# A change to a kernel

A Trainium2 kernel in raw Bass. Each change is traced through the code before it is run; then its result is given, and at the end why.

## The inputs

From the reference program:

~~~python
D_MODEL = 1024
BATCH = 1
SEQ = 256
DEPTH = 2
ROPE_THETA = 10000.0
NORM_EPS = 1e-6
NEG_INF = -1e30
TINY = 1e-30
D_FF = 2816
Q_BLOCK = 128
MLA_HEADS = 8
MLA_NOPE = 64
MLA_ROPE = 32
MLA_V = 64
MLA_Q_LORA = 256
MLA_KV_LORA = 128
GLA_HEADS = 4
GLA_DK = 64
GLA_DV = 128
GLA_GATE_RANK = 16
GLA_GATE_TAU = 16.0
GLA_CHUNK = 64
NSA_HEADS = 16
NSA_KV_GROUPS = 4
NSA_HEAD_DIM = 64
NSA_CMP_LEN = 32
NSA_CMP_STRIDE = 16
NSA_CMP_HIDDEN = 128
NSA_SEL_LEN = 64
NSA_TOP_N = 16
NSA_WINDOW = 512
NSA_Q_BLOCK = 64
NSA_FORCE_SCORE = 1e4
HY_SPLITS = (MLA_Q_LORA, MLA_KV_LORA, MLA_ROPE, GLA_HEADS * GLA_DK, GLA_HEADS * GLA_DK,
             GLA_HEADS * GLA_DV, GLA_GATE_RANK, GLA_HEADS * GLA_DV)
HY_IN = sum(HY_SPLITS)
HY_OUT = MLA_HEADS * MLA_V + GLA_HEADS * GLA_DV
NSA_KV_WIDTH = NSA_KV_GROUPS * NSA_HEAD_DIM
NSA_SPLITS = (NSA_HEADS * NSA_HEAD_DIM,) + (NSA_KV_WIDTH,) * 6 + (NSA_HEADS * 3,)
NSA_IN = sum(NSA_SPLITS)
NSA_OUT = NSA_HEADS * NSA_HEAD_DIM
H_NA = 4
def setup_inputs(seed=0):
    out = dict(first_inputs(seed))
    for name, value in second_inputs(seed + 1).items():
        if name != "x":
            out[name + "_2"] = value
    return out
def setup_inputs(seed=0):
    import zlib
    import numpy as np
    out = dict(_drawn_inputs(seed))
    spreads = {}
    factors = {'mla_q_norm': 8.0,
     'mla_kv_norm': 5.238,
     'gla_out_norm': 5.513,
     'nsa_pos_k': 8.0,
     'q_norm_g_2': 5.713,
     'k_norm_g_2': 5.696,
     'norm2_g_2': 3.517,
     'conv_b_2': 5.088,
     'rpb_2': 4.168}
    for name, (base, spread) in spreads.items():
        noise = np.random.default_rng([zlib.crc32(name.encode()), seed]).standard_normal(out[name].shape)
        drawn = base * np.exp(spread * noise) if base else spread * noise
        out[name] = jnp.asarray(drawn.astype(out[name].dtype))
    for name, factor in factors.items():
        out[name] = (out[name] * factor).astype(out[name].dtype)
    return out
~~~

## The kernel

This version passes the check below. Parts that the changes do not touch are left out, as marked.

~~~python
from contextlib import ExitStack
import numpy as np
import concourse.bass as bass
from concourse import mybir
F32 = mybir.dt.float32
F32R = mybir.dt.float32r
BF16 = mybir.dt.bfloat16
I32 = mybir.dt.int32
ALU = mybir.AluOpType
ACT = mybir.ActivationFunctionType
X_AXIS = mybir.AxisListType.X
P = 128
S = 256
NT = S // P
D = 1024
KD = D // P
D_FF = 2816
STEPS = D_FF // 256
EPS = 1e-6
# ... lines 20 to 23 left out
NSPLIT = 3
HY_CQ, HY_CKV, HY_KR, HY_GQ, HY_GK, HY_GV, HY_GA, HY_GR, HY_IN = 0, 256, 384, 416, 672, 928, 1440, 1456, 1968
MLA_H, MLA_NOPE, MLA_ROPE, MLA_QK = 8, 64, 32, 96
GLA_H, GLA_DV, GLA_C, GLA_R = 4, 128, 64, 16
NS_Q, NS_KC, NS_VC, NS_KS, NS_VS, NS_KW, NS_VW, NS_G, NS_IN = 0, 1024, 1280, 1536, 1792, 2048, 2304, 2560, 2608
# ... lines 29 to 42 stand in the diff
                  ("ffn1", FFN_UNITS), ("ffn2", FFN_UNITS), ("nsa_in", 11), ("mix1", OUT_UNITS),
                  ("ffn3", FFN_UNITS), ("sec_in0", 10), ("mix2", OUT_UNITS), ("ffn4", FFN_UNITS),
                  ("sec_in1", 10), ("mix3", OUT_UNITS), ("ffn5", FFN_UNITS)]:
    U[_name] = _at
    _at += _n
N_UNITS = _at
TURN = {n: q for q, n in enumerate(["n0", "n1", "m0", "n2", "n3", "n4", "m1", "n5",
# ... lines 50 to 58 left out
PROJ0 = {"hy": 0, "nsa": 8, "sec0": 19, "sec1": 29}
# ... lines 60 to 68 left out
G_NORM, G_OUT, G_Q, G_KV, N_GAIN = 0, 80, 96, 98, 99
def shape_constants():
# ... lines 71 to 86 left out
    col = GRID - 1 - p % GRID
    c0 = np.clip(col - 8, 0, GRID - 16)
    kc = np.arange(GRID)
# ... lines 90 to 101 left out
    for k, f in (("cos", 0), ("sin", 1)):
        one = tables(t, 500000.0, 16)[f]
# ... lines 104 to 107 left out
def build(nc, stream, consts, gains, conv, x, positions, pos_rows, cmp_w1, cmp_w2, final_gain, gla_gain,
          gla_a2, gla_ba, q_gain2, k_gain2, rpb2, out):
    ctx = ExitStack()
    with ctx:
        def sb(name, shape, dt=F32):
            return ctx.enter_context(nc.sbuf_tensor(name, shape, dt))
        def sem(name):
            return ctx.enter_context(nc.semaphore(name))
        bank = [ctx.enter_context(nc.psum_tensor(f"bank{i}", [P, 512], F32)) for i in range(8)]
# ... lines 117 to 119 left out
        X = sb("X", [P, NT, D])
        xt_hi = sb("xt_hi", [P, KD, S], F32R)
        xt_lo = sb("xt_lo", [P, KD, S], F32R)
        proj = sb("proj", [P, NT, NS_IN])
        work = sb("work", [P, 2 * 2048])
        QT = sb("QT", [P, 16 * S])
        KT = sb("KT", [P, 12 * S])
# ... lines 127 to 131 left out
        gcol = sb("gcol", [P, N_GAIN])
        ccol = sb("ccol", [P, 2, 4, 22])
        ident_b = sb("ident_b", [P, P], BF16)
        causal_b = sb("causal_b", [P, P], BF16)
        head_gain = sb("head_gain", [P, 2, 6, 64])
# ... lines 137 to 140 left out
        pos_i = sb("pos_i", [P, 3], I32)
# ... lines 142 to 148 left out
        ss = sb("ss", [P, 56])
        ms = sb("ms", [P, 56])
        rstd = sb("rstd", [P, 56])
# ... lines 152 to 156 left out
        def const(name):
            return cst[:, C[name][0]:C[name][1]]
        ident = const("ident")
        xn = work[:, 0:2048].rearrange("p (t d) -> p t d", t=NT)
        na_bias = work[:, 2048:4096].rearrange("p (t h s) -> p t h s", t=NT, h=4)
        act_g = QT[:, 0:1024].rearrange("p (b n) -> p b n", b=2)
        h_f = QT[:, 1024:1536]
        conv_y = QT[:, 1536:2560].rearrange("p (b n) -> p b n", b=2)
        qT = QT[:, :].rearrange("p (h s) -> p h s", s=S)
        kT = KT[:, :].rearrange("p (h s) -> p h s", s=S)
# ... lines 167 to 173 stand in the diff
        xt_ps, xth, xtl = sem("xt_ps"), sem("xth"), sem("xtl")
        actg_done, mul_done, hh_done, hl_done = sem("actg_done"), sem("mul_done"), sem("hh_done"), sem("hl_done")
        cv_mid, cv_left, cv_done = sem("cv_mid"), sem("cv_left"), sem("cv_done")
        pj_evac = sem("pj_evac")
        ft_ready_d, ft_ready_p = sem("ft_ready_d"), sem("ft_ready_p")
        ft_ps, ft_a, ft_d = sem("ft_ps"), sem("ft_a"), sem("ft_d")
        s_done, nm_done, exp_done, t_done = sem("s_done"), sem("nm_done"), sem("exp_done"), sem("t_done")
        pt_evac, pv_done, o_done = sem("pt_evac"), sem("pv_done"), sem("o_done")
        mix_ready = sem("mix_ready")
        dve_own, act_own, pool_own = sem("dve_own"), sem("act_own"), sem("pool_own")
        const_ready, rope_arg, rope_tab = sem("const_ready"), sem("rope_arg"), sem("rope_tab")
        mla_sq, mla_ms, mla_rs, mla_cn, mla_tp, mla_ch, mla_cl, mla_q, mla_kv, mla_up = (
            sem("mla_" + n) for n in ("sq", "ms", "rs", "cn", "tp", "ch", "cl", "q", "kv", "up"))
        g_tp, g_ev, g_evd, g_z, g_ln, g_la, g_b, g_bt, g_d, g_e, g_qk, g_a, g_am, g_kt, g_kd, g_kv, g_st, g_o, \
            g_ms, g_rs, g_sr = (sem("g_" + n) for n in (
                "tp", "ev", "evd", "z", "ln", "la", "b", "bt", "d", "e", "qk", "a", "am", "kt", "kd", "kv", "st",
                "o", "ms", "rs", "sr"))
        c_w, c_dup, c_tp, c_m, c_h, c_b, c_hid, c_kc, c_kr, c_kt, c_kcT, c_s, c_sc, c_e, c_p, c_pt, c_pe, c_pv, \
            c_gate = (sem("c_" + n) for n in (
# ... lines 193 to 199 stand in the diff
        def ffn_unit(f, kind, s):
            u0 = U[f"ffn{f}"]
            if kind == "d":
                return u0 + (FFN_UNITS - 1 if s == STEPS - 1 else 3 * s + 4)
            g = u0 if s == 0 else u0 + 3 * s - 1
            return g if kind == "g" else g + 1
        def ffn_steps(eng, f, triple):
            triple(f, 0, None)
            triple(f, 1, None)
            with eng.Fori(0, 4) as i:
# ... lines 210 to 237 left out
        def ft_groups(stage):
            if stage == "mla":
                gs = [([(lambda t, h=h: work[:, 2048 + t * 1024 + h * 128:2048 + t * 1024 + h * 128 + 64])
                        for h in (2 * g, 2 * g + 1)], 64, [kT[0:64, 2 * g:2 * g + 2, :]]) for g in range(4)]
                gs.append(([lambda t: proj[:, t, HY_KR - 64:HY_KR + 32]], 96, None))
                gs += [([(lambda t, h=h: work[:, t * 768 + h * 96:t * 768 + h * 96 + 96])
                         for h in (2 * g, 2 * g + 1)], 96, [qT[0:96, 2 * g:2 * g + 2, :]]) for g in range(4)]
                return gs
            if stage == "nsa":
                src = [NS_Q + 64 * h for h in range(16)] + [NS_KS + 64 * g for g in range(4)] + \
# ... lines 248 to 257 stand in the diff
            return 0.125 if stage == "nsa" and g < NS_H // 2 else 1.0
        def ncols(job, qt):
            return P if job["causal"] and qt == 0 else S
# ... lines 261 to 266 left out
        def q_(i):
            return QT[:, i * 512:(i + 1) * 512]
# ... lines 269 to 283 left out
        def rotate(eng, lnk, x1, x2, cos, sin, t1, t2):
            lnk(eng.tensor_tensor(t1, x1, sin, ALU.mult))
            lnk(eng.tensor_tensor(t2, x2, sin, ALU.mult))
            lnk(eng.tensor_tensor(x1, x1, cos, ALU.mult))
            lnk(eng.tensor_tensor(x2, x2, cos, ALU.mult))
            lnk(eng.tensor_tensor(x1, x1, t2, ALU.subtract))
            lnk(eng.tensor_tensor(x2, x2, t1, ALU.add))
        def rope_heads(eng, lnk, view, off, half, cos_t, sin_t, tmp):
            n = view.shape[1]
            x1 = view[:, :, off:off + half]
            x2 = view[:, :, off + half:off + 2 * half]
            cos = cos_t.unsqueeze(1).to_broadcast([P, n, half])
            sin = sin_t.unsqueeze(1).to_broadcast([P, n, half])
# ... lines 297 to 319 stand in the diff
                sp.dma_start(raw[:, j, :], stream[u]).then_inc(raw_in[j], 16)
            for j in range(NRAW):
# ... lines 322 to 334 left out
        def _(pe):
# ... lines 336 to 343 left out
            def norm(n):
                pe.wait_ge(xn0, n + 1)
                pe.wait_ge(xn1, n + 1)
                xt_transposes(f"n{n}", xn)
# ... lines 348 to 361 left out
            def project(stage, u0, blocks, turn):
                p0 = PROJ0[stage]
                for c, width in enumerate(blocks):
                    if c >= 4:
                        pe.wait_ge(pj_evac, p0 + c - 3)
                    token_major(u0 + c, stage, width, bank[c % 4], turn if c == 0 else None)
            def mix_out(m):
                u0 = U[f"mix{m}"]
# ... lines 370 to 424 left out
            def ffn(f):
                ffn_steps(pe, f, triple)
                ffn_down(f, STEPS - 1, None)
            def feature_major(stage):
# ... lines 429 to 434 stand in the diff
                        else:
                            pe.wait_ge(ft_d, d0 + (g - 4) // 2 + 1)
                    for n, src in enumerate(srcs):
                        for t in range(NT):
                            ins = pe.transpose(bank[g % 4][0:rows, (2 * n + t) * P:(2 * n + t + 1) * P], src(t), ident)
                    ins.then_inc(ft_ps, 1)
            def attention(stage):
                jobs, j0 = heads[stage], JOB0[stage]
                def scores(i):
# ... lines 444 to 448 left out
                    if stage[:3] == "sec" and i == 12:
                        pe.wait_ge(na_ready, int(stage[3]) + 1)
# ... lines 451 to 470 left out
                def values(i):
                    if i < 0:
                        return
                    pe.wait_ge(pt_evac, j0 + i + 1)
                    g = i // 4
                    if i % 4 == 0 and g >= 2:
                        pe.wait_ge(o_done, j0 // 4 + g - 1)
                    job = jobs[i]
                    for qt in range(NT):
                        blocks = [(n, kt) for n, (q, kt) in enumerate(pt_blocks(job)) if q == qt]
                        for m, (n, kt) in enumerate(blocks):
                            at = qt * 256 + (i % 4) * 64
                            ins = pe.matmul(bank[4 + g % 2][:, at:at + 64], pts_of(i % 2, n * P, (n + 1) * P),
                                            job["v"](kt), start=(m == 0), stop=(m == len(blocks) - 1))
                    ins.then_inc(pv_done, 1)
# ... lines 486 to 491 left out
            def wait_ft(stage):
                pe.wait_ge(ft_a, FT_A0[stage] + (FT_GROUPS[stage] + 1) // 2)
                pe.wait_ge(ft_d, FT_D0[stage] + FT_GROUPS[stage] // 2)
            def gla():
                pe.wait_ge(pj_evac, 8)
# ... lines 497 to 518 left out
                for t in range(NT):
                    for h in range(GLA_H):
                        r = slice(64 * (h % 2), 64 * (h % 2) + 64)
                        c = (h // 2) * S + t * P
                        at = (2 * t + h // 2) * P
# ... lines 524 to 556 left out
            def mla():
# ... lines 558 to 592 left out
                pe.wait_ge(ft_ready_d, 1)
                pe.wait_ge(ft_ready_p, 1)
# ... lines 595 to 619 left out
            def compressed_attention():
# ... lines 621 to 637 left out
                for t in range(NT):
                    for h in range(NS_H):
                        g, j = h // 4, h % 4
                        r = slice(32 * g, 32 * g + 32)
                        at = (t * 4 + j) * 64
# ... lines 643 to 662 left out
            pe.wait_ge(ft_ready_d, 2)
            pe.wait_ge(ft_ready_p, 2)
# ... lines 665 to 670 left out
            xt_transposes("m1", O)
            mix_out(1)
            norm(5)
            ffn(3)
# ... lines 675 to 682 stand in the diff
                pe.wait_ge(mix_ready, 3 + l)
                xt_transposes(f"m{2 + l}", O)
                mix_out(2 + l)
                norm(7 + 2 * l)
                ffn(4 + l)
        @block.scalar
        def _(act):
            own = [0]
            def link(ins):
                own[0] += 1
                ins.then_inc(act_own, 1)
                act.wait_ge(act_own, own[0])
            def split(u, i=None):
                if u >= N_UNITS:
                    return
                sl = u % NSPLIT
                act.wait_ge(raw_in[sl], on(16 * (u // NRAW + 1), 32, i))
# ... lines 700 to 706 stand in the diff
                        act.wait_ge(x_in, 16)
# ... lines 708 to 713 stand in the diff
            def evac_xt(name, g0):
                q = TURN[name]
                for k in range(KD):
                    act.wait_ge(xt_ps, 4 * q + k // 2 + 1)
# ... lines 718 to 729 stand in the diff
                    split(u)
            def triple(f, s, i):
                par = s % 2
                split(ffn_unit(f, "g", s) + NSPLIT, i)
                split(ffn_unit(f, "u", s) + NSPLIT, i)
# ... lines 735 to 750 left out
            def ffn(f):
                ffn_steps(act, f, triple)
                split(ffn_unit(f, "d", STEPS - 1) + NSPLIT)
            def feature_major(stage):
                a0, g0 = FT_A0[stage], FT_A0[stage] + FT_D0[stage]
                for g, (srcs, rows, dst) in enumerate(ft_groups(stage)):
# ... lines 757 to 759 left out
                    if dst is None:
                        src = bank[g % 4][64:96, 0:S]
# ... lines 762 to 764 left out
                    else:
                        src = bank[g % 4][0:rows, :].rearrange("p (h s) -> p h s", h=2)
                        act.activation(dst[0], src, ACT.Copy, scale=ft_scale(stage, g)).then_inc(ft_a, 1)
            def attention(stage):
                jobs, j0 = heads[stage], JOB0[stage]
                for i, job in enumerate(jobs):
# ... lines 771 to 775 left out
                    for qt in range(NT):
                        n = ncols(job, qt)
                        act.activation(p_of(i % 2, qt, 0, n), bank[i % 2][:, qt * S:qt * S + n], ACT.Exp,
                                       bias=negmax[:, i % 4, qt:qt + 1],
# ... lines 780 to 786 stand in the diff
                             (head_gain[:, :, 0:3, :], q_gain2.rearrange("l r d -> (l r d)").partition_broadcast(P)
                              .rearrange("p (l r d) -> p l r d", l=2, r=3)),
# ... lines 789 to 803 stand in the diff
            act.activation(gla_q, bank[0][:, :], ACT.Copy, scale=0.125).then_inc(g_ev, 1)
            act.wait_ge(g_tp, 3)
            act.wait_ge(g_evd, 1)
# ... lines 807 to 822 left out
            for n, (c, w) in enumerate(((HY_CQ, 256), (HY_CKV, 128))):
                for t in range(NT):
                    act.activation(prob[:, 0:w], proj[:, t, c:c + w], ACT.Square,
                                   accum_out=ss[:, 8 + 2 * n + t:9 + 2 * n + t]).then_inc(mla_sq, 1)
                    act.wait_ge(mla_sq, 2 * n + t + 1)
            for k in range(3):
                act.wait_ge(mla_tp, 1 if k < 2 else 2)
                src = bank[0][:, k * S:(k + 1) * S] if k < 2 else bank[1][:, 0:S]
                act.activation(xt_hi[:, k, :], src, ACT.Copy, scale=gcol[:, G_Q + k:G_Q + k + 1]).then_inc(mla_ch, 1)
            split(U["uq"] + NSPLIT)
            act.wait_ge(unit_used, U["uq"] + 1)
# ... lines 834 to 850 left out
            act.wait_ge(pj_evac, PROJ0["nsa"] + len(NSA_BLOCKS))
            act.activation(gate[:, :, :], proj[:, :, NS_G:NS_G + 48], ACT.Sigmoid).then_inc(c_gate, 1)
            for m, b in enumerate((4, 5)):
                act.wait_ge(c_b, m + 1)
                dst = hid[m].rearrange("p (g n) -> p g n", g=4)[:, :, 0:NCMP]
                src = bank[b][:, 0:60].rearrange("p (g n) -> p g n", g=4)
                act.activation(dst, src, ACT.Silu, bias=small[:, 0, m:m + 1]).then_inc(c_hid, 1)
# ... lines 858 to 861 left out
            evac_xt("m1", None)
            mix_out(1)
            norm(5)
            ffn(3)
            for t in range(NT):
                act.wait_ge(x_upd, 4 * 6 - 2 + 2 * t)
# ... lines 868 to 879 stand in the diff
                for t in range(NT):
                    for n, (c, w) in enumerate(((0, 256), (256, 384), (640, 384))):
                        act.activation(work[:, t * 1024 + c:t * 1024 + c + w], O[:, t, c:c + w], ACT.Square,
                                       accum_out=ss[:, 2 * n + t:2 * n + t + 1]).then_inc(e_m, 1)
                evac_xt(f"m{2 + l}", G_OUT + 8 * l)
                mix_out(2 + l)
                norm(7 + 2 * l)
                ffn(4 + l)
        @block.vector
        def _(dve):
            own = [0]
            def link(ins):
                own[0] += 1
                ins.then_inc(dve_own, 1)
                dve.wait_ge(dve_own, own[0])
            def split(u, i=None):
                if u >= N_UNITS:
                    return
                sl = u % NSPLIT
                dve.wait_ge(hi_done, on(u + 1, 6, i))
                dve.tensor_tensor(w_lo[:, sl, :], raw[:, sl, :], w_hi[:, sl, :].bitcast(F32),
                                  ALU.subtract).then_inc(lo_done, 1)
            def mean_squares(r, lo, n, scale):
                return dve.tensor_scalar(ms[:, lo:lo + n], ss[:, lo:lo + n], scale, EPS, ALU.mult, ALU.add)
            def norm(n):
                r = rms_turn(n)
                dve.wait_ge(sq_done, 2 * (r + 1))
                mean_squares(r, 0, 2, 1.0 / D).then_inc(ms_done, 1)
                dve.wait_ge(rstd_done, r + 1)
                dve.tensor_scalar(xn[:, 0, :], X[:, 0, :], rstd[:, 0:1], None, ALU.mult).then_inc(xn0, 1)
                lo_xt(f"n{n}", G_NORM + 8 * n)
            def lo_xt(name, g0):
                q = TURN[name]
                for k in range(KD):
                    dve.wait_ge(xth, 8 * q + 2 * (k // 2) + 2)
                    src = bank[4 + k // 2][:, (k % 2) * S:(k % 2 + 1) * S]
                    hi = xt_hi[:, k, :].bitcast(F32)
                    if g0 is None:
                        ins = dve.tensor_tensor(xt_lo[:, k, :], src, hi, ALU.subtract)
                    else:
# ... lines 920 to 928 stand in the diff
                    dst = X[:, t, half * 512:(half + 1) * 512]
                    dve.scalar_tensor_tensor(dst, bank[first_bank + j][:, :], scale, dst, ALU.mult, ALU.add).then_inc(x_upd, 1)
            def mix_out(m):
                u0 = U[f"mix{m}"]
                for c in range(OUT_UNITS):
                    if c == OUT_UNITS - 1:
                        dve.wait_ge(unit_used, u0 + OUT_UNITS)
                        update_x(1.0, 0)
                    split(u0 + c + NSPLIT)
            def triple(f, s, i):
# ... lines 939 to 941 left out
                if f >= 4:
                    l = f - 4
                    for j in range(2):
                        y, g = conv_y[:, par, j * S:(j + 1) * S], bank[2 * par][:, j * S:(j + 1) * S]
                        dve.wait_ge(cv_mid, on(2 * (l * STEPS + s) + 2, 4, i))
                        dve.scalar_tensor_tensor(y[:, 1:S], g[:, 0:S - 1], tap(l, 0, s, j, i), y[:, 1:S], ALU.mult,
                                                 ALU.add).then_inc(cv_left, 1)
# ... lines 949 to 963 left out
            def ffn(f):
                ffn_steps(dve, f, triple)
                dve.wait_ge(unit_used, U[f"ffn{f}"] + FFN_UNITS)
                update_x(0.5 if f < 4 else 1.0, 4)
                split(ffn_unit(f, "d", STEPS - 1) + NSPLIT)
            def feature_major(stage):
                d0, g0 = FT_D0[stage], FT_A0[stage] + FT_D0[stage]
                for g, (srcs, rows, dst) in enumerate(ft_groups(stage)):
# ... lines 972 to 974 left out
                    src = bank[g % 4][0:rows, :].rearrange("p (h s) -> p h s", h=2)
                    dve.tensor_scalar(dst[0], src, ft_scale(stage, g), None, ALU.mult).then_inc(ft_d, 1)
# ... lines 977 to 1017 left out
            def nsa_out(g, gp, pv):
# ... lines 1019 to 1021 left out
                r = rsum[:, gp, :, :].unsqueeze(3).to_broadcast([P, 2, 4, 64])
                t_ = work[:, 0:512].rearrange("p (t h d) -> p t h d", t=2, h=4)
                link(dve.tensor_tensor(t_, pv, r, ALU.mult))
                dst = O[:, :, h0 * 64:h0 * 64 + 256].rearrange("p t (h d) -> p t h d", h=4)
                dve.tensor_tensor(dst, dst, t_, ALU.add).then_inc(o_done, 1)
                dve.wait_ge(o_done, JOB0["nsa"] // 4 + g + 1)
# ... lines 1028 to 1033 stand in the diff
            fr = const("freq")
            for j in range(3):
                link(dve.tensor_scalar(ang[:, j, :], fr, pos_f[:, j:j + 1], None, ALU.mult))
            TWO_PI = 2 * np.pi
            C1 = 6.28125
            C2 = float(np.float32(np.round((TWO_PI - C1) * 2 ** 20) / 2 ** 20))
            C3 = float(np.float32(TWO_PI - C1 - C2))
            MAGIC = 1.5 * 2 ** 23
            def reduced(dst, shift):
                k = rsin[:, :, :]
                link(dve.tensor_scalar(k, ang[:, :, :], float(1 / TWO_PI), 0.25 * shift, ALU.mult, ALU.add))
                link(dve.tensor_scalar(k, k, MAGIC, MAGIC, ALU.add, ALU.subtract))
                link(dve.scalar_tensor_tensor(dst, k, -C1, ang[:, :, :], ALU.mult, ALU.add))
                link(dve.scalar_tensor_tensor(dst, k, -C2, dst, ALU.mult, ALU.add))
                link(dve.scalar_tensor_tensor(dst, k, -C3, dst, ALU.mult, ALU.add))
                if shift:
                    link(dve.tensor_scalar(dst, dst, float(np.pi / 2), None, ALU.add))
# ... lines 1051 to 1060 stand in the diff
            dve.wait_ge(pj_evac, 8)
            dve.memset(gla_aT[0:32, :], 1.0).then_inc(g_evd, 1)
            dve.memset(gla_qz, 0.0).then_inc(g_evd, 1)
# ... lines 1064 to 1069 left out
            last = b4[:, :, :, 63:64].to_broadcast([P, 2, 4, 64])
            dve.tensor_tensor(chunks(gla_d), b4, last, ALU.subtract).then_inc(g_d, 1)
# ... lines 1072 to 1123 left out
            for n, (c, w) in enumerate(((HY_CQ, 256), (HY_CKV, 128))):
                for t in range(NT):
                    v = proj[:, t, c:c + w]
                    dve.tensor_scalar(v, v, rstd[:, 8 + 2 * n + t:9 + 2 * n + t], None, ALU.mult).then_inc(mla_cn, 1)
            for k in range(3):
                dve.wait_ge(mla_ch, 2 if k < 2 else 3)
                src = bank[0][:, k * S:(k + 1) * S] if k < 2 else bank[1][:, 0:S]
# ... lines 1131 to 1133 left out
            dve.wait_ge(unit_used, U["ukv"] + 1)
# ... lines 1135 to 1144 left out
            dve.sem_inc(ft_ready_d, 1)
# ... lines 1146 to 1148 left out
            dve.sem_inc(mix_ready, 1)
# ... lines 1150 to 1158 left out
            for m, mt in enumerate((m_k, m_v)):
# ... lines 1160 to 1163 left out
                for gp in range(2):
                    dve.wait_ge(c_tp, 2 * m + gp + 1)
                    src = bank[2 * m + gp][:, :].rearrange("p (g s) -> p g s", g=2)
                    dve.tensor_copy(mt[0:64, 2 * gp:2 * gp + 2, :], src[0:64, :, :]).then_inc(c_m, 1)
                    dve.tensor_copy(mt[64:128, 2 * gp:2 * gp + 2, 0:S - 1], src[64:128, :, 1:S]).then_inc(c_m, 1)
# ... lines 1169 to 1177 left out
            dve.sem_inc(c_kr, 1)
# ... lines 1179 to 1181 left out
            dve.sem_inc(ft_ready_d, 1)
# ... lines 1183 to 1188 left out
            add = const("cmp_add").rearrange("p (t n) -> p t n", t=2)
# ... lines 1190 to 1201 left out
            dve.tensor_reduce(small[:, 2, :], pc.rearrange("p (h n) -> p h n", n=32), X_AXIS, ALU.add).then_inc(c_p, 1)
# ... lines 1203 to 1216 left out
            for t in range(NT):
                for g in range(NS_GR):
                    h0 = t * 16 + g * 4
                    dst = O[:, t, g * 256:(g + 1) * 256].rearrange("p (h d) -> p h d", h=4)
                    src = bank[4 + g][:, t * 256:(t + 1) * 256].rearrange("p (h d) -> p h d", h=4)
                    link(dve.tensor_tensor(dst, src, small[:, 1, h0:h0 + 4].unsqueeze(2).to_broadcast([P, 4, 64]),
                                           ALU.mult))
            dve.sem_inc(c_gate, 1)
            attention("nsa", nsa_out)
            dve.sem_inc(mix_ready, 1)
            lo_xt("m1", None)
            mix_out(1)
            norm(5)
            ffn(3)
# ... lines 1231 to 1234 left out
            frow = O[:, 0, :]
            for t in range(NT):
                dve.scalar_tensor_tensor(X[:, t, :], X[:, t, :], rstd[:, t:t + 1], frow, ALU.mult,
# ... lines 1238 to 1253 stand in the diff
                for n, w in enumerate((256, 384, 384)):
# ... lines 1255 to 1261 stand in the diff
                        link(dve.tensor_scalar(v, v, rstd[:, 2 * n + t:2 * n + t + 1], None, ALU.mult))
                dve.sem_inc(mix_ready, 1)
                lo_xt(f"m{2 + l}", G_OUT + 8 * l)
                mix_out(2 + l)
                norm(7 + 2 * l)
                ffn(4 + l)
        @block.gpsimd
        def _(pool):
            own = [0]
            def link(ins):
                own[0] += 1
                ins.then_inc(pool_own, 1)
                pool.wait_ge(pool_own, own[0])
            def inv_sqrt(lo, n):
                return pool.tensor_tensor(rstd[:, lo:lo + n], ms[:, lo:lo + n], neg_half[:, lo:lo + n], ALU.pow)
            def norm(r):
                pool.wait_ge(ms_done, r + 1)
                inv_sqrt(0, 2).then_inc(rstd_done, 1)
            def fetch_bias(l):
                for r2 in range(2):
                    for qt in range(NT):
                        for h in range(4):
                            at = rpb2[l, h, 7 - (2 * qt + r2), 15:16]
                            src = bass.AP(tensor=at.tensor, offset=at.offset - (GRID - 1), ap=[[1, 64], [31, 4], [1, 64]])
                            pool.dma_start(na_bias[64 * r2:64 * r2 + 64, qt, h, :], src).then_inc(b_in, 16)
            def mask_bias(l):
# ... lines 1288 to 1290 left out
                pool.tensor_tensor(v, v, m, ALU.add).then_inc(na_ready, 1)
            pool.wait_ge(cst_in, 16)
# ... lines 1293 to 1296 left out
            inv_sqrt(16, 8).then_inc(g_rs, 1)
            pool.wait_ge(pj_evac, 8)
# ... lines 1299 to 1302 left out
            pool.sem_inc(ft_ready_p, 1)
            pool.wait_ge(mla_ms, 1)
            inv_sqrt(8, 4).then_inc(mla_rs, 1)
# ... lines 1306 to 1310 left out
            pool.wait_ge(pj_evac, 8 + 11)
            for m, c in enumerate((NS_KC, NS_VC)):
                for t in range(NT):
                    src = proj[:, t, c:c + 256].rearrange("p (g d) -> p g d", g=4)
                    for e in range(2):
                        ins = pool.tensor_copy(dup[:, m, t, :, e, :], src)
                ins.then_inc(c_dup, 1)
            for c, n in ((NS_Q, 16), (NS_KS, 4), (NS_KW, 4)):
                v = proj[:, 1, c:c + n * 64].rearrange("p (h d) -> p h d", h=n)
                rope_heads(pool, link, v, 0, 32, rcos[:, 1, 16:48], rsin[:, 1, 16:48], QT[:, 2048:3072])
            pool.sem_inc(ft_ready_p, 1)
            norm(5)
            pool.dma_start(O[:, 0, :], final_gain.partition_broadcast(P)).then_inc(f_in, 16)
# ... lines 1324 to 1337 stand in the diff
    s = np.zeros((N_UNITS, P, UNIT), np.float32)
    def columns(u, w, c0, n):
# ... lines 1340 to 1343 left out
    def ffn(f, gate, up, down):
        u0 = U[f"ffn{f}"]
        for t in range(STEPS):
            g = u0 + max(3 * t - 1, 0)
            columns(g, gate, 256 * t, 256)
            columns(g + 1, up, 256 * t, 256)
            rows(u0 + (FFN_UNITS - 1 if t == STEPS - 1 else 3 * t + 4), down, 256 * t)
    def project(u0, w, blocks):
        for c, n in enumerate(blocks):
# ... lines 1353 to 1362 stand in the diff
    s[U["ukv"]][:, 0:1024] = a["mla_w_ukv"][0]
    for m, w in enumerate((a["hy_w_out"][0], a["nsa_w_out"][0], a["w_out_2"][0], a["w_out_2"][1])):
        for c in range(OUT_UNITS):
            rows(U[f"mix{m}"] + c, w, 256 * c)
    return s
def _lay_out(a):
    def cols(v):
        return np.ascontiguousarray(v.reshape(-1, P).T)
    norms = [a["ffn_norm"][0, 0], a["mix_norm"][0], a["ffn_norm"][0, 1], a["ffn_norm"][1, 0], a["mix_norm"][1],
             a["ffn_norm"][1, 1], a["norm1_g_2"][0], a["norm2_g_2"][0], a["norm1_g_2"][1], a["norm2_g_2"][1]]
    gains = np.concatenate([cols(np.stack(norms)), cols(a["out_norm_g_2"]), cols(a["mla_q_norm"]),
                            cols(a["mla_kv_norm"])], 1)
    conv = np.concatenate([a["conv_w_2"], a["conv_b_2"][:, None]], 1).reshape(2, 4, D_FF // P, P).transpose(3, 0, 1, 2)
# ... lines 1376 to 1400 left out
~~~

## The check

Each version is built for the chip and then run in the instruction-level simulator with its race detector on. The run must end, and the outputs must be finite and agree with the reference within bounds. A version can fail by a data race, a semaphore race, a deadlock, NaN or inf, wrong values, a read of memory that it has not written, or a refusal by the build. The simulator fills memory that was never written with NaN and refuses most reads of bytes that still belong to an earlier tile.

## Change 1, to the kernel above

~~~diff
--- before.py
+++ after.py
@@ -29,14 +29,18 @@
 NS_H, NS_GR = 16, 4
 CMP_LEN, CMP_STRIDE = 32, 16
 NCMP = (S - CMP_LEN) // CMP_STRIDE + 1
-QA, KA, VA, QD, KDL, VD, QC, KC, VC, SEC_IN = 0, 256, 512, 768, 1152, 1536, 1920, 2304, 2432, 2560
+SEC_W = dict(qa=256, ka=256, va=256, qd=384, kd=384, vd=384, qc=384, kc=128, vc=128)
+SEC_ORDER = ("qa", "ka", "qd", "kd", "qc", "kc", "va", "vd", "vc")
+QA, KA, QD, KDL, QC, KC, VA, VD, VC = (sum(SEC_W[m] for m in SEC_ORDER[:i]) for i in range(9))
+SEC_IN = sum(SEC_W.values())
+SEC_KINDS = ((QA, 8, 0, 1), (QD, 12, 8, 4), (QC, 8, 20, 6))
 GRID = 64
 HY_BLOCKS = [256] * 7 + [HY_IN - 7 * 256]
 NSA_BLOCKS = [256] * 10 + [NS_IN - 10 * 256]
 SEC_BLOCKS = [256] * 10
 FFN_UNITS = 3 * STEPS
 FFN_NORM = [0, 2, 3, 5, 7, 9]
-N_PAR = 11
+N_PAR = 10
 OUT_UNITS = 4
 _at, U = 0, {}
 for _name, _n in [("ffn0", FFN_UNITS), ("hy_in", 8), ("uq", 1), ("ukv", 1), ("mix0", OUT_UNITS),
@@ -167,7 +171,7 @@
         raw_in = [sem(f"raw_in{i}") for i in range(NRAW)]
         hi_done, lo_done = sem("hi_done"), sem("lo_done")
         unit_used = sem("unit_used")
-        x_in, cst_in, par_in = sem("x_in"), sem("cst_in"), sem("par_in")
+        x_in, cst_in, gain_in, par_in = sem("x_in"), sem("cst_in"), sem("gain_in"), sem("par_in")
         x_upd = sem("x_upd")
         sq_done, ms_done, rstd_done = sem("sq_done"), sem("ms_done"), sem("rstd_done")
         xn0, xn1 = sem("xn0"), sem("xn1")
@@ -193,7 +197,7 @@
                 "w", "dup", "tp", "m", "h", "b", "hid", "kc", "kr", "kt", "kcT", "s", "sc", "e", "p", "pt", "pe",
                 "pv", "gate"))
         b_in, b_free, na_ready = sem("b_in"), sem("b_free"), sem("na_ready")
-        e_sq, e_ms, e_rs, e_m = sem("e_sq"), sem("e_ms"), sem("e_rs"), sem("e_m")
+        e_sq, e_ms, e_rt, e_rs, e_m = sem("e_sq"), sem("e_ms"), sem("e_rt"), sem("e_rs"), sem("e_m")
         f_in = sem("f_in")
         stored = sem("stored")
         block = ctx.enter_context(nc.Block())
@@ -248,10 +252,10 @@
                       [NS_KW + 64 * g for g in range(4)]
                 dst = [(qT, h) for h in range(16)] + [(kT, g) for g in range(8)]
             else:
-                src = [QA + 64 * h for h in range(4)] + [QD + 64 * h for h in range(6)] + \
-                      [QC + 64 * h for h in range(6)] + [KA + 64 * h for h in range(4)] + \
-                      [KDL + 64 * h for h in range(6)] + [KC + 64 * h for h in range(2)]
-                dst = [(qT, h) for h in range(16)] + [(kT, g) for g in range(12)]
+                src, dst = [], []
+                for q, k, nq, nk, q0, k0 in ((QA, KA, 4, 4, 0, 0), (QD, KDL, 6, 6, 4, 4), (QC, KC, 6, 2, 10, 10)):
+                    src += [q + 64 * h for h in range(nq)] + [k + 64 * h for h in range(nk)]
+                    dst += [(qT, q0 + h) for h in range(nq)] + [(kT, k0 + h) for h in range(nk)]
             return [([(lambda t, c=c: proj[:, t, c:c + 64]) for c in src[2 * g:2 * g + 2]], 64,
                      [dst[2 * g][0][0:64, dst[2 * g][1]:dst[2 * g][1] + 2, :]]) for g in range(len(src) // 2)]
         def ft_scale(stage, g):
@@ -297,23 +301,28 @@
             t1 = tmp[:, 0:n * half].rearrange("p (h d) -> p h d", h=n)
             t2 = tmp[:, n * half:2 * n * half].rearrange("p (h d) -> p h d", h=n)
             rotate(eng, lnk, x1, x2, cos, sin, t1, t2)
-        def sec_heads(eng, lnk, t, l, tmp):
-            def head_view(c, n):
-                return proj[:, t, c:c + n * 64].rearrange("p (h d) -> p h d", h=n)
-            for c, n, o in ((QA, 8, 0), (QD, 12, 8), (QC, 8, 20)):
-                r = rstd[:, t * 28 + o:t * 28 + o + n].unsqueeze(2).to_broadcast([P, n, 64])
-                lnk(eng.tensor_tensor(head_view(c, n), head_view(c, n), r, ALU.mult))
-            for c, n, row in ((QA, 4, 0), (KA, 4, 3), (QD, 6, 1), (KDL, 6, 4), (QC, 6, 2), (KC, 2, 5)):
-                g = head_gain[:, l, row, :].unsqueeze(1).to_broadcast([P, n, 64])
-                lnk(eng.tensor_tensor(head_view(c, n), head_view(c, n), g, ALU.mult))
-            one = [const(n)[:, t * 8:(t + 1) * 8] for n in ("cos1", "sin1")]
-            rope_heads(eng, lnk, head_view(QD, 12), 0, 8, one[0], one[1], tmp)
-            v = proj[:, t, QC:QC + 512].rearrange("p (h r d) -> p h r d", h=8, r=2)
-            cos, sin = (const(n)[:, t * 32:(t + 1) * 32].rearrange("p (r d) -> p r d", r=2).unsqueeze(1)
-                        .to_broadcast([P, 8, 2, 16]) for n in ("cosax", "sinax"))
-            t1 = tmp[:, 0:256].rearrange("p (h r d) -> p h r d", h=8, r=2)
-            t2 = tmp[:, 256:512].rearrange("p (h r d) -> p h r d", h=8, r=2)
-            rotate(eng, lnk, v[:, :, :, 0:16], v[:, :, :, 16:32], cos, sin, t1, t2)
+        def head_rms(tile, n):
+            _, heads_n, o, _ = SEC_KINDS[n]
+            return tile[:, 0:56].rearrange("p (t h) -> p t h", t=NT)[:, :, o:o + heads_n]
+        def sec_heads(eng, lnk, n, t, l, tmp):
+            def head_view(c, m):
+                return proj[:, t, c:c + m * 64].rearrange("p (h d) -> p h d", h=m)
+            c, m, o, _ = SEC_KINDS[n]
+            r = rstd[:, t * 28 + o:t * 28 + o + m].unsqueeze(2).to_broadcast([P, m, 64])
+            lnk(eng.tensor_tensor(head_view(c, m), head_view(c, m), r, ALU.mult))
+            for c1, m1, row in (((QA, 4, 0), (KA, 4, 3)), ((QD, 6, 1), (KDL, 6, 4)), ((QC, 6, 2), (KC, 2, 5)))[n]:
+                g = head_gain[:, l, row, :].unsqueeze(1).to_broadcast([P, m1, 64])
+                lnk(eng.tensor_tensor(head_view(c1, m1), head_view(c1, m1), g, ALU.mult))
+            if n == 1:
+                one = [const(k)[:, t * 8:(t + 1) * 8] for k in ("cos1", "sin1")]
+                rope_heads(eng, lnk, head_view(QD, 12), 0, 8, one[0], one[1], tmp)
+            if n == 2:
+                v = proj[:, t, QC:QC + 512].rearrange("p (h r d) -> p h r d", h=8, r=2)
+                cos, sin = (const(k)[:, t * 32:(t + 1) * 32].rearrange("p (r d) -> p r d", r=2).unsqueeze(1)
+                            .to_broadcast([P, 8, 2, 16]) for k in ("cosax", "sinax"))
+                t1 = tmp[:, 0:256].rearrange("p (h r d) -> p h r d", h=8, r=2)
+                t2 = tmp[:, 256:512].rearrange("p (h r d) -> p h r d", h=8, r=2)
+                rotate(eng, lnk, v[:, :, :, 0:16], v[:, :, :, 16:32], cos, sin, t1, t2)
         @block.sync
         def _(sp):
             def load(u, j):
@@ -429,6 +438,11 @@
                 a0, d0 = FT_A0[stage], FT_D0[stage]
                 g0 = a0 + d0
                 for g, (srcs, rows, _) in enumerate(ft_groups(stage)):
+                    for n, (_, _, o, _) in enumerate(SEC_KINDS):
+                        if stage[:3] == "sec" and g == o // 2:
+                            pe.wait_ge(ft_ready_p, 3 + 3 * int(stage[3]) + n)
+                            if n == 2:
+                                pe.wait_ge(ft_ready_d, 3 + int(stage[3]))
                     if g >= 4:
                         if g % 2 == 0:
                             pe.wait_ge(ft_a, a0 + (g - 4) // 2 + 1)
@@ -675,8 +689,7 @@
             for l in range(2):
                 norm(6 + 2 * l)
                 project(f"sec{l}", U[f"sec_in{l}"], SEC_BLOCKS, TURN[f"n{6 + 2 * l}"])
-                pe.wait_ge(ft_ready_d, 3 + l)
-                pe.wait_ge(ft_ready_p, 3 + l)
+                pe.wait_ge(pj_evac, PROJ0[f"sec{l}"] + len(SEC_BLOCKS))
                 feature_major(f"sec{l}")
                 wait_ft(f"sec{l}")
                 attention(f"sec{l}")
@@ -700,7 +713,7 @@
                 if u >= NSPLIT:
                     act.wait_ge(unit_used, on(u - NSPLIT + 1, 6, i))
                 act.activation(w_hi[:, sl, :], raw[:, sl, :], ACT.Copy).then_inc(hi_done, 1)
-            def norm(n):
+            def norm(n, between=None):
                 r = rms_turn(n)
                 for t in range(NT):
                     if n == 0:
@@ -708,6 +721,8 @@
                     else:
                         act.wait_ge(x_upd, 4 * r - 2 + 2 * t)
                     act.activation(xn[:, t, :], X[:, t, :], ACT.Square, accum_out=ss[:, t:t + 1]).then_inc(sq_done, 1)
+                if between:
+                    between()
                 act.wait_ge(rstd_done, r + 1)
                 act.activation(xn[:, 1, :], X[:, 1, :], ACT.Copy, scale=rstd[:, 1:2]).then_inc(xn1, 1)
                 evac_xt(f"n{n}", G_NORM + 8 * n)
@@ -718,12 +733,26 @@
                     scale = 1.0 if g0 is None else gcol[:, g0 + k:g0 + k + 1]
                     act.activation(xt_hi[:, k, :], bank[4 + k // 2][:, (k % 2) * S:(k % 2 + 1) * S], ACT.Copy,
                                    scale=scale).then_inc(xth, 1)
-            def project(stage, u0, blocks):
+            def project(stage, u0, blocks, after=None):
                 for c, width in enumerate(blocks):
                     split(u0 + c + NSPLIT)
                     act.wait_ge(unit_used, u0 + c + 1)
                     src = bank[c % 4][:, :].rearrange("p (t n) -> p t n", t=2)
                     act.activation(proj[:, :, c * 256:c * 256 + width], src[:, :, 0:width], ACT.Copy).then_inc(pj_evac, 1)
+                    if after:
+                        after(c)
+            def sec_rms(l, c):
+                for n, (col, m, _, last) in enumerate(SEC_KINDS):
+                    if c == last:
+                        act.wait_ge(pj_evac, PROJ0[f"sec{l}"] + c + 1)
+                        if n:
+                            act.wait_ge(e_ms, 4 * l + n)
+                        for t in range(NT):
+                            act.activation(work[:, t * m * 64:(t + 1) * m * 64], proj[:, t, col:col + m * 64],
+                                           ACT.Square).then_inc(e_sq, 1)
+                    if c == last + (1 if n < 2 else 0):
+                        act.wait_ge(e_ms, 4 * l + n + 1)
+                        act.activation(head_rms(rstd, n), head_rms(ms, n), ACT.Sqrt).then_inc(e_rt, 1)
             def mix_out(m):
                 for c in range(OUT_UNITS):
                     u = U[f"mix{m}"] + c + NSPLIT
@@ -780,7 +809,8 @@
                                        accum_out=sums[:, (i // 4) % 2, qt, i % 4:i % 4 + 1]).then_inc(exp_done, 1)
             act.dma_start(X[:, :, :], x[0].rearrange("(t p) d -> p t d", p=P)).then_inc(x_in, 16)
             act.dma_start(cst[:, :], consts).then_inc(cst_in, 16)
-            for dst, src in ((gcol[:, :], gains), (pos_i[:, :], positions), (ccol[:, :, :, :], conv),
+            act.dma_start(gcol[:, :], gains).then_inc(gain_in, 16)
+            for dst, src in ((pos_i[:, :], positions), (ccol[:, :, :, :], conv),
                              (a2[0:GLA_R, :], gla_a2[0]), (a2[GLA_R:GLA_R + 1, :], gla_ba),
                              (w2[:, 0, :], cmp_w2[0]), (w2[:, 1, :], cmp_w2[1]), (posr[:, :, :], pos_rows),
                              (gla_row[:, :], gla_gain[0].partition_broadcast(P)),
@@ -789,15 +819,13 @@
                              (head_gain[:, :, 3:6, :], k_gain2.rearrange("l r d -> (l r d)").partition_broadcast(P)
                               .rearrange("p (l r d) -> p l r d", l=2, r=3))):
                 act.dma_start(dst, src).then_inc(par_in, 16)
+            act.wait_ge(gain_in, 16)
+            norm(0, lambda: [split(u) for u in range(NSPLIT)])
+            ffn(0)
+            act.wait_ge(par_in, 16 * N_PAR)
             act.wait_ge(rope_arg, 1)
             act.activation(rsin[:, :, :], red[:, :, :], ACT.Sin).then_inc(rope_tab, 1)
-            act.wait_ge(rope_arg, 2)
             act.activation(rcos[:, :, :], tmp48[:, :, :], ACT.Sin).then_inc(rope_tab, 1)
-            for u in range(NSPLIT):
-                split(u)
-            act.wait_ge(par_in, 16 * N_PAR)
-            norm(0)
-            ffn(0)
             norm(1)
             project("hy", U["hy_in"], HY_BLOCKS)
             act.wait_ge(g_tp, 1)
@@ -868,12 +896,7 @@
                 act.activation(xn[:, t, :], X[:, t, :], ACT.Square, accum_out=ss[:, t:t + 1]).then_inc(sq_done, 1)
             for l in range(2):
                 norm(6 + 2 * l)
-                project(f"sec{l}", U[f"sec_in{l}"], SEC_BLOCKS)
-                act.wait_ge(pj_evac, PROJ0[f"sec{l}"] + len(SEC_BLOCKS))
-                for t in range(NT):
-                    for c, w, o in ((QA, 512, 0), (QD, 768, 512), (QC, 512, 1280)):
-                        act.activation(work[:, t * 2048 + o:t * 2048 + o + w], proj[:, t, c:c + w],
-                                       ACT.Square).then_inc(e_sq, 1)
+                project(f"sec{l}", U[f"sec_in{l}"], SEC_BLOCKS, lambda c: sec_rms(l, c))
                 feature_major(f"sec{l}")
                 attention(f"sec{l}")
                 act.wait_ge(o_done, (JOB0[f"sec{l}"] + 16) // 4)
@@ -920,9 +943,31 @@
                         ins = dve.scalar_tensor_tensor(xt_lo[:, k, :], src, gcol[:, g0 + k:g0 + k + 1], hi,
                                                        ALU.mult, ALU.subtract)
                     ins.then_inc(xtl, 1)
-            def project(u0, blocks):
+            def project(u0, blocks, after=None):
                 for c in range(len(blocks)):
                     split(u0 + c + NSPLIT)
+                    if after:
+                        after(c)
+            def sec_rms(l, c):
+                for n, (_, m, o, last) in enumerate(SEC_KINDS):
+                    if c == last:
+                        dve.wait_ge(e_sq, 6 * l + 2 * n + 2)
+                        link(dve.tensor_reduce(head_rms(ss, n), work[:, 0:2 * m * 64].rearrange(
+                            "p (t h d) -> p t h d", t=NT, d=64), X_AXIS, ALU.add))
+                        dve.tensor_scalar(head_rms(ms, n), head_rms(ss, n), 1.0 / 64, EPS, ALU.mult,
+                                          ALU.add).then_inc(e_ms, 1)
+                    if c == last + (1 if n < 2 else 0):
+                        dve.wait_ge(e_rt, 3 * l + n + 1)
+                        r, q = head_rms(rstd, n), head_rms(ss, n)
+                        link(dve.reciprocal(r, r))
+                        link(dve.tensor_tensor(q, r, r, ALU.mult))
+                        link(dve.tensor_tensor(q, q, head_rms(ms, n), ALU.mult))
+                        link(dve.tensor_scalar(q, q, -0.5, 1.5, ALU.mult, ALU.add))
+                        dve.tensor_tensor(r, r, q, ALU.mult).then_inc(e_rs, 1)
+                        dve.wait_ge(e_rs, 4 * l + n + 1)
+                if c == SEC_KINDS[2][3] + 1:
+                    sec_heads(dve, link, 2, 0, l, QT[:, 2560:3072])
+                    dve.sem_inc(ft_ready_d, 1)
             def update_x(scale, first_bank):
                 for j in range(4):
                     t, half = j // 2, j % 2
@@ -1028,6 +1073,9 @@
             dve.wait_ge(cst_in, 16)
             dve.tensor_copy(ident_b[:, :], ident)
             dve.tensor_copy(causal_b[:, :], const("causal")).then_inc(const_ready, 1)
+            norm(0)
+            for u in range(NSPLIT):
+                split(u)
             dve.wait_ge(par_in, 16 * N_PAR)
             link(dve.tensor_scalar(head_gain[:, :, 0:3, :], head_gain[:, :, 0:3, :], 0.125, None, ALU.mult))
             link(dve.tensor_copy(pos_f[:, :], pos_i[:, :]))
@@ -1051,10 +1099,7 @@
                 link(dve.tensor_scalar(dst, dst, 3.1415925, -3.1415925, ALU.min, ALU.max))
             reduced(tmp48[:, :, :], 1)
             reduced(red[:, :, :], 0)
-            dve.sem_inc(rope_arg, 2)
-            for u in range(NSPLIT):
-                split(u)
-            norm(0)
+            dve.sem_inc(rope_arg, 1)
             ffn(0)
             norm(1)
             project(U["hy_in"], HY_BLOCKS)
@@ -1238,16 +1283,7 @@
                                          ALU.mult).then_inc(x_upd, 2)
             for l in range(2):
                 norm(6 + 2 * l)
-                project(U[f"sec_in{l}"], SEC_BLOCKS)
-                dve.wait_ge(e_sq, 6 * (l + 1))
-                for t in range(NT):
-                    link(dve.tensor_reduce(ss[:, t * 28:(t + 1) * 28],
-                                           work[:, t * 2048:t * 2048 + 1792].rearrange("p (h d) -> p h d", d=64),
-                                           X_AXIS, ALU.add))
-                dve.tensor_scalar(ms[:, 0:56], ss[:, 0:56], 1.0 / 64, EPS, ALU.mult, ALU.add).then_inc(e_ms, 1)
-                dve.wait_ge(e_rs, 2 * l + 1)
-                sec_heads(dve, link, 0, l, QT[:, 0:1024])
-                dve.sem_inc(ft_ready_d, 1)
+                project(U[f"sec_in{l}"], SEC_BLOCKS, lambda c: sec_rms(l, c))
                 feature_major(f"sec{l}")
                 attention(f"sec{l}", sec_out)
                 dve.wait_ge(e_m, 6 * (l + 1))
@@ -1255,7 +1291,7 @@
                     link(dve.tensor_scalar(ms[:, 2 * n:2 * n + 2], ss[:, 2 * n:2 * n + 2], 1.0 / w, EPS, ALU.mult,
                                            ALU.add))
                 dve.sem_inc(e_ms, 1)
-                dve.wait_ge(e_rs, 2 * l + 2)
+                dve.wait_ge(e_rs, 4 * l + 4)
                 for t in range(NT):
                     for n, (c, w) in enumerate(((0, 256), (256, 384), (640, 384))):
                         v = O[:, t, c:c + w]
@@ -1324,14 +1360,14 @@
             norm(6)
             for l in range(2):
                 norm(7 + 2 * l)
-                pool.wait_ge(e_ms, 2 * l + 1)
                 fetch_bias(l)
-                inv_sqrt(0, 56).then_inc(e_rs, 1)
-                pool.wait_ge(e_rs, 2 * l + 1)
-                sec_heads(pool, link, 1, l, QT[:, 2048:3072])
-                pool.sem_inc(ft_ready_p, 1)
+                for n in range(3):
+                    pool.wait_ge(e_rs, 4 * l + n + 1)
+                    for t in ((0, 1) if n < 2 else (1,)):
+                        sec_heads(pool, link, n, t, l, QT[:, 3072:4096])
+                    pool.sem_inc(ft_ready_p, 1)
                 mask_bias(l)
-                pool.wait_ge(e_ms, 2 * l + 2)
+                pool.wait_ge(e_ms, 4 * l + 4)
                 inv_sqrt(0, 6).then_inc(e_rs, 1)
                 norm(8 + 2 * l)
 def _stream(a):
@@ -1353,10 +1389,12 @@
             columns(u0 + c, w, 256 * c, n)
     for f in range(4):
         ffn(f, *(a[n][f // 2, f % 2] for n in ("ffn_w_gate", "ffn_w_up", "ffn_w_down")))
+    at = dict(zip(SEC_W, np.cumsum([0] + list(SEC_W.values()))))
+    sec_cols = np.concatenate([at[m] + np.arange(SEC_W[m]) for m in SEC_ORDER])
     for l in range(2):
         gu = a["w_gate_up_2"][l]
         ffn(4 + l, gu[:, :D_FF], gu[:, D_FF:], a["w_down_2"][l])
-        project(U[f"sec_in{l}"], a["w_in_2"][l], SEC_BLOCKS)
+        project(U[f"sec_in{l}"], a["w_in_2"][l][:, sec_cols], SEC_BLOCKS)
     project(U["hy_in"], a["hy_w_in"][0], HY_BLOCKS)
     project(U["nsa_in"], a["nsa_w_in"][0], NSA_BLOCKS)
     s[U["uq"]][:, 0:1536] = a["mla_w_uq"][0].reshape(2, P, 768).transpose(1, 0, 2).reshape(P, 1536)
~~~

### Trace

1. Hunks in order.
- Constants: `SEC_ORDER` repacks the section projection columns. `SEC_KINDS` is new and `N_PAR` becomes 10.
- Semaphores `gain_in` and `e_rt` are new.
- `ft_groups`: the section source and destination order becomes A, D, C with q and k together.
- `head_rms` is new. `sec_heads` takes a kind `n`.
- PE `feature_major` waits per kind. The PE main path waits on `pj_evac` instead of `ft_ready_*`.
- ACT: `norm` gains `between`, and `project` gains `after`. `sec_rms` does squares into `work` and Sqrt into `rstd`. `gcol` loads on `gain_in`, and the Sin pair moves behind `ffn(0)`.
- DVE: `project` gains `after`, and `sec_rms` does the reduction plus a Newton step. `norm(0)` and the splits move before `par_in`. `rope_arg` rises by 1. The final wait is `e_rs` 4l+4.
- Pool: `fetch_bias` no longer waits for `e_ms`. Three kinds run, with scratch `QT[:, 3072:4096]`.
- `_stream`: columns of `w_in_2` are permuted.

2. Column layout. The sums give QA 0, KA 256, QD 512, KDL 896, QC 1280, KC 1664, VA 1792, VD 2048, VC 2432, total 2560. The name tuple matches `SEC_ORDER` one for one. In `_stream`, `at` follows the insertion order of `SEC_W`: 0, 256, 512, 768, 1152, 1536, 1920, 2304, 2432. These are exactly the old offsets, so the permutation is correct. Kind A covers 0..511 (blocks 0 and 1, last 1). D covers 512..1279 (last 4) and C covers 1280..1791 (last 6). All three `last` entries agree.

3. Feature groups. A has 8 heads (groups 0-3), D has 12 (4-9), C has 8 (10-13). `o // 2` gives 0, 4, 10. No pair crosses from qT to kT, since 4, 6 and 2 are even. Destinations stay qT 0-3, 4-9, 10-15 and kT 0-3, 4-9, 10-11. There are still 14 groups, so the ACT and DVE shares are 7 each.

4. Parameter loads. The remaining tuple holds positions, conv, two for a2, two for w2, posr, gla_row and two for head_gain: 10, equal to `N_PAR`. Does DVE read `gcol` in `lo_xt` for n0 with no wait for its DMA? `dve.wait_ge(xth, ...)` comes first, and ACT raises `xth` only after `act.wait_ge(gain_in, 16)`. X is covered likewise: `sq_done` follows ACT's `x_in` wait.

5. Startup cycle. ACT squares, then splits 0..2 on `raw_in` only (`u >= NSPLIT` is false), then waits for `rstd_done`. DVE needs `sq_done`, posts `ms_done`, and Pool answers. PE transposes n0, ACT evacuates, DVE makes xt_lo, then DVE splits 0..2. PE needs `lo_done` only for unit 0, after the transposes. DVE then computes the rope arguments and enters `ffn(0)` without waiting for `rope_tab`. Pool's lines before its norm are left out, so its exact place there is unseen.

6. Sin moved past `ffn(0)`. Do `red` and `tmp48` survive? Their declarations are left out. The printed aliases on QT and work do not name them. ACT writes `rsin`, which DVE used as scratch `k`, after `rope_arg` reaches 1, which follows linked operations. One increment after both reductions covers both Sin reads. `rope_tab` still totals 2.

7. RMS handshake at l=0. ACT c=1: evacuate, wait for own `pj_evac`, two squares, `e_sq`=2. DVE c=1: split, wait for `e_sq` 2, linked reduce, `e_ms`=1. ACT c=2: wait for 1, Sqrt, `e_rt`=1. DVE c=2: reciprocal and Newton, `e_rs`=1.
At c=4: ACT waits for `e_ms` 1 and posts `e_sq`=4; DVE posts `e_ms`=2. At c=5: `e_rt`=2, `e_rs`=2. At c=6: `e_sq`=6, `e_ms`=3, `e_rt`=3, `e_rs`=3, since kind 2 has no extra block.
The tail adds `e_ms`=4 and Pool's `e_rs`=4. For l=1 the thresholds are 5, 6, 7, 8 for both, `e_sq` 8, 10, 12 and `e_rt` 4, 5, 6.

8. Deadlock in that interleaving? When DVE blocks at c=1 it has split through u0+4. PE needs only u0+1 for ACT's evacuation. At c=6 DVE has split u0+9, and ACT's block 6 needs unit u0+6. ACT's waits at c=2 and c=5 are answered by DVE's previous callbacks. No loop forms.

9. Mixed increments on `e_rs`. DVE adds 5 only after `dve.wait_ge(e_rs, 4 * l + 4)` at l=0, which requires Pool's fourth. No threshold can be met by the other engine's increment early.

10. Same-engine hazards. The Vector page says the pipeline drain does not make a read-after-write safe. The reduce is linked before the `ms` operation. The `ms` write reaches the later `q * ms` through `e_ms`, ACT and `e_rt`. Reciprocal and each Newton step are linked, and the last is followed by `dve.wait_ge(e_rs, ...)`.
Values: r = 1/sqrt(ms), times 1.5 - 0.5 r² ms, is a correct Newton step, so Sqrt's error is reduced.

11. `work` reuse. Squares span at most 2*12*64 = 1536 columns. n=0 overwrites xn after ACT has observed the transposes through `xt_ps`; later kinds wait for `e_ms`, so the prior reduce is done. Does the early `fetch_bias` collide? It writes `work[:, 2048:4096]`; the old squares reached 3840, the new ones stop at 1536. The O squares reach 2048 at most. The older l=0 attention reads precede DVE's `ms_done` for the l=1 norm, which Pool waits for.

12. Statistic columns. `head_rms` touches t*28+o.. and kinds are disjoint, so Pool may read kind 0 of `rstd` while ACT writes kind 1. ACT's first `rstd` write overlaps column 0:1 read by DVE for xn0. That read precedes `xn0`, the transposes and `xt_ps`. For l=1, Pool's reads of `rstd` precede its own `rstd_done`. The four-dimensional reduce input has an innermost run of 64 and a [P, 2, m] output, so the shapes agree.

13. `proj` and QT. Pool rewrites kinds 0 and 1 for both t after `e_rs`, which follows the squares that read those columns. Later evacuations go to other columns. Kind 2 is divided: DVE t=0, Pool t=1.
DVE scratch `QT[:, 2560:3072]` starts where conv_y ends. Groups 0-9 write QT columns 0..2559 only. Heads 10-15 (2560..4095) could overwrite live scratch, but PE starts group 10 after `ft_ready_p` 5 and `ft_ready_d` 3.
Pool's increments run 3, 4, 5, then 6, 7, 8, matching `3 + 3 * int(stage[3]) + n`. DVE gives 3, then 4.

14. Removed PE waits. Transposes reuse banks 0-3, and V columns feed attention. `pe.wait_ge(pj_evac, PROJ0 + 10)` covers the last evacuations and the V blocks.

15. Weighing. No printed line yields a fault. The riskiest new access is the transposed group 10 write into QT scratch, closed by the n == 2 waits on both `ft_ready_p` and `ft_ready_d`. Unseen storage of `red` and `tmp48` across `ffn(0)` leaves some doubt. The forecast is that the version passes.

Verdict before the run: it passes the check (chance of passing: 86 in 100).

### Result

The version passed the check.

## Why change 1 passed

A near version failed with a data race:

~~~text
PsumBankConflict: PSUM bank conflict (core 0): PE WRITE(bank0) and the earlier Activation READ(bank0) both use PSUM bank 0, partitions 0-31, and nothing orders them: the earlier instruction is Activation instruction #532 and engine PE is only synchronized with Activation instructions through #529.
Prior Instruction I-9303 : ACT Activation wait:S[unit_used]>=170 out=[dt.float32@proj_set+2048:[[5216, 128], [2608, 2], [1, 256]]] in=[dt.float32@bank0_set:[[512, 128], [1, 512]], 0, 1, 0] func=ActivationFunctionType.Copy  update:S[pj_evac]++1
[cut]
~~~

From that version to this one (the hunks that bear on the fault; 4 others are left out):

~~~diff
--- before.py
+++ after.py
@@ -685,6 +690,5 @@
                 norm(6 + 2 * l)
                 project(f"sec{l}", U[f"sec_in{l}"], SEC_BLOCKS, TURN[f"n{6 + 2 * l}"])
-                pe.wait_ge(ft_ready_d, 3 + l)
-                pe.wait_ge(ft_ready_p, 3 + l)
+                pe.wait_ge(pj_evac, PROJ0[f"sec{l}"] + len(SEC_BLOCKS))
                 feature_major(f"sec{l}")
                 wait_ft(f"sec{l}")
~~~

Feature-major transposes start again at bank 0, while the projection's last evacuations may still be reading banks 0 to 3. PE cannot infer their completion from the head work, because kinds A, D and C are finished by block 6 and the blocks after that carry only V.

In the near version PE waited only for `pe.wait_ge(ft_ready_d, 3 + l)` and `pe.wait_ge(ft_ready_p, 3 + l)` before `feature_major`. Its message names the unordered evacuation: `unit_used` >= 170, bank0, output at proj+2048. With `sec_in0` at unit 161, `u0 + c + 1` = 170 gives block 8, and 8 * 256 = 2048. That is Activation #532, while PE was synchronized only through #529. The PE write is likely the first group's transpose into `bank[g % 4]`.

This version waits `pe.wait_ge(pj_evac, PROJ0[f"sec{l}"] + len(SEC_BLOCKS))`: 19 + 10 = 29, then 29 + 10 = 39. Only ACT's evacuations raise that semaphore, so 29 covers blocks 8 and 9. The message states the conflict. The Trainium skill's PSUM page asks for two engines on one bank and quadrant to be semaphore-guarded, reads included. The old waits were enough before the change because the head work began only after all ten evacuations. No chip run is shown.

The trace in hindsight. The forecast was right. Step 14 decided it: `pj_evac` at `PROJ0` + 10 covers the V blocks and the last evacuations of banks 0-3, and cover for these evacuations before `feature_major` is what the near version lacked. Step 15 ranked the QT scratch write as riskiest; the near run's reported conflict was on bank 0. The pass settles, for the simulator, the doubt about `red` and `tmp48` living across `ffn(0)` (steps 6 and 15), whose declarations are left out. Step 5's place of Pool's first norm and step 3's 7 and 7 share also rested on left-out lines.

To carry over. When work after a projection is started early, on partial columns, check that the engine reusing the projection's PSUM banks still waits for the last evacuation, not only for the partial results it consumes.
